# A change to a kernel

A Trainium2 kernel in Tile for eight cores. Each change is traced through the code before it is run; then its result is given, and at the end why.

## The inputs

From the reference program:

~~~python
D_MODEL = 2048
BATCH = 1
SEQ = 256
DEPTH = 1
CHUNK = 64
M_WIDTH = D_MODEL // 2
R_WIDTH = D_MODEL - M_WIDTH
M_HEADS = 4
M_HEAD_DIM = M_WIDTH // M_HEADS
R_BLOCKS = 8
R_BLOCK_DIM = R_WIDTH // R_BLOCKS
CONV_WIDTH = 4
LRU_C = 8.0
N_GROUPS = 4
EXPERTS_PER_GROUP = 8
N_EXPERTS = N_GROUPS * EXPERTS_PER_GROUP
TOP_K = 2
D_EXPERT = D_MODEL // 4
MOE_BLOCK = 128
EPS = 1e-6
IN_SPLITS = [M_WIDTH, M_WIDTH, M_WIDTH, M_WIDTH, M_HEADS, M_HEADS, R_WIDTH, R_WIDTH]
IN_WIDTH = sum(IN_SPLITS)
kernel_name = 'hybrid_mlstm_rglru_hmoe_block'
_first_inputs = setup_float32
_narrow_inputs = setup_float32
~~~

The reference program's inputs, by name, type and shape, before any split over the cores:

~~~text
x: bfloat16 [1, 256, 2048]
c: bfloat16 [1, 2048]
w_ada: bfloat16 [1, 2048, 12288]
b_ada: bfloat16 [1, 12288]
w_in: bfloat16 [1, 2048, 6152]
b_gates: bfloat16 [1, 8]
conv_qk: bfloat16 [1, 4, 2048]
mh_norm_g: bfloat16 [1, 1024]
lru_conv_w: bfloat16 [1, 4, 1024]
lru_conv_b: bfloat16 [1, 1024]
w_lru_a: bfloat16 [1, 8, 128, 128]
b_lru_a: bfloat16 [1, 1024]
w_lru_x: bfloat16 [1, 8, 128, 128]
b_lru_x: bfloat16 [1, 1024]
lru_lambda: bfloat16 [1, 1024]
lru_norm_g: bfloat16 [1, 1024]
w_out: bfloat16 [1, 2048, 2048]
w_group: bfloat16 [1, 2048, 4]
b_group: bfloat16 [1, 4]
w_router: bfloat16 [1, 2048, 32]
b_router: bfloat16 [1, 32]
w_e_gate: bfloat16 [1, 32, 2048, 512]
w_e_up: bfloat16 [1, 32, 2048, 512]
w_e_down: bfloat16 [1, 32, 512, 2048]
final_g: bfloat16 [2048]
~~~

## The kernel

This version passes the check below. Parts that the changes do not touch are left out, as marked.

~~~python
import numpy as np
from contextlib import ExitStack
from concourse import bass, mybir
BF = mybir.dt.bfloat16
F32 = mybir.dt.float32
I32 = mybir.dt.int32
OP = mybir.AluOpType
AF = mybir.ActivationFunctionType
AX = mybir.AxisListType
A4 = ("core_a", "core_b")
A8 = ("core_a", "core_b", "hbm")
ALL = [list(range(8))]
EPS = 1e-6
LN64 = 4.1588830833596715
def input_shard_spec():
    return {
        "mh_norm_g": (None, A4),
        "lru_conv_w": (None, None, A4),
        "lru_conv_b": (None, A4),
        "b_lru_a": (None, A4),
        "b_lru_x": (None, A4),
        "lru_lambda": (None, A4),
# ... lines 23 to 30 left out
def kernel(tc, ins, outs):
    nc = tc.nc
    V, S, G, T, Y = nc.vector, nc.scalar, nc.gpsimd, nc.tensor, nc.sync
# ... lines 34 to 39 left out
    h4 = pid // 2
    par = pid % 2
    with tc.sbuf_pool(name="cst", bufs=1) as cst, tc.sbuf_pool(name="wring", bufs=11) as wring, \
            tc.sbuf_pool(name="big", bufs=3) as big, tc.sbuf_pool(name="sm", bufs=2) as sm, \
            tc.psum_pool(name="pa", bufs=4) as pa, tc.psum_pool(name="pb", bufs=4) as pb:
        def bank(pool=pb):
            return pool.tile([128, 512], F32, name="bank")
        def wtile():
            return wring.tile([128, 4096], BF, name="w")
        def bigt(dt=BF):
            return big.tile([128, 4096], BF, name="bigt")
        ag1 = cst.tile([128, 8, 4], F32, name="ag1")
        agh = cst.tile([128, 8, 38], F32, name="agh")
        yall = cst.tile([128, 8, 2, 256], BF, name="yall")
        x1all = cst.tile([128, 8, 2, 256], BF, name="x1all")
        lgall = cst.tile([128, 8, 2, 37], F32, name="lgall")
        rs = yall
        fin = x1all
        fss = cst.tile([128, 8, 2], F32, name="fss")
        stream = []
        def dep(inst, other, sync=False):
            tc.add_manual_dep(inst.ins, other.ins.name, mybir.DependencyInfo(mybir.DependencyClass.Sync if sync else mybir.DependencyClass.NoSync, mybir.DependencyReason.DATA), reason="order")
        def bulk1(out, in_, **kw):
            d = Y.dma_start(out=out, in_=in_, **kw)
            if len(stream) >= 4:
                dep(d, stream[-4], True)
            stream.append(d)
        def bulk(out, in_, split, **kw):
            for q in range(4):
                if split == 1 and out.shape[1] == 2:
                    o, i = out[:, q // 2, (q % 2) * 1024:(q % 2 + 1) * 1024], in_[:, q // 2, (q % 2) * 1024:(q % 2 + 1) * 1024]
                else:
                    w = out.shape[1] // 4
                    o, i = out[:, q * w:(q + 1) * w], in_[:, q * w:(q + 1) * w]
                bulk1(o, i, **kw)
        def table(name, after):
            p = S.preload_act_table_set(name)
            if after is not None:
                dep(p, after)
            return p
        cT = cst.tile([128, 16], BF, name="cT")
        Y.dma_start(out=cT[:], in_=ins["c"][0].rearrange("(p a) -> p a", a=16))
        brow = cst.tile([6, 256], BF, name="brow")
        G.dma_start(out=brow[:], in_=ins["b_ada"][0].rearrange("(s r c) -> s r c", s=6, r=8)[:, bass.ds(pid, 1), :].rearrange("s r c -> s (r c)"))
        prow = cst.tile([14, 256], BF, name="prow")
# ... lines 85 to 89 left out
        x_sb = big.tile([128, 2, 2048], BF, name="bigt")
# ... lines 91 to 94 left out
        wada = {}
        def load_ada(s):
            t = wtile()
            v = t[:].rearrange("p (a c) -> p a c", c=256)
            bulk(v, wav[:, :, s, bass.ds(pid, 1), :].rearrange("p a r c -> p a (r c)"), 8)
            wada[s] = v
# ... lines 101 to 103 left out
        wr = cst.tile([128, 2, 36], BF, name="wr")
        bg = cst.tile([1, 8], BF, name="bg")
        brt = cst.tile([1, 36], BF, name="brt")
        fgb = cst.tile([128, 256], BF, name="fgb")
        wlr = cst.tile([128, 2, 2, 128], BF, name="wlr")
        oh = cst.tile([128, 16], F32, name="oh")
        xsh = cst.tile([128, 2, 256], BF, name="xsh")
        wiv = ins["w_in"][0].rearrange("(a p) c -> p a c", p=128)
        c0 = par * 4104
        def load_in(c, cond=None):
            t = wtile()
            v = t[:].rearrange("p (a c) -> p a c", c=256)
            kw = {} if cond is None else dict(cond=cond)
            bulk(v, wiv[:, :, bass.ds(c, 256)], 8, **kw)
            return v
        evn = par < 1
        wA = load_in(h4 * 256 + c0)
        wB = load_in(h4 * 256 + c0 + 1024)
        wg = cst.tile([128, 16, 8], BF, name="wg")
        Y.dma_start(out=wg[:], in_=wiv[:, :, 4096:4104])
        Y.dma_start(out=oh[:], in_=sel_tab[bass.ds(pid, 1), :].rearrange("o c -> (o c)").partition_broadcast(128))
        Y.dma_start(out=bg[:], in_=ins["b_gates"][:])
        Y.dma_start(out=wr[:, :, 0:4], in_=ins["w_group"][0].rearrange("(i p) c -> p i c", p=128))
        Y.dma_start(out=wr[:, :, 4:36], in_=ins["w_router"][0].rearrange("(i p) c -> p i c", p=128))
# ... lines 128 to 131 left out
        wC = load_in(h4 * 256 + 2048, evn)
        wD = load_in(h4 * 256 + 3072, evn)
# ... lines 134 to 142 left out
        wex = []
# ... lines 144 to 155 left out
        idf = cst.tile([128, 128], F32, name="idf")
        G.memset(idf[:], 0.0)
        G.affine_select(out=idf[:], in_=idf[:], compare_op=OP.not_equal, fill=1.0, base=0, pattern=[[-1, 128]], channel_multiplier=1)
        idb = cst.tile([128, 128], BF, name="idb")
        V.tensor_copy(idb[:], idf[:])
        onef = cst.tile([128, 128], F32, name="onef")
        V.memset(onef[:], 1.0)
        oneb = cst.tile([128, 256], BF, name="oneb")
        V.memset(oneb[:], 1.0)
        e6 = cst.tile([6, 6, 2], BF, name="e6")
        V.memset(e6[:], 0.0)
        V.tensor_copy(e6[:, :, 0], idf[0:6, 0:6])
        upf = cst.tile([128, 128], F32, name="upf")
        G.affine_select(out=upf[:], in_=onef[:], compare_op=OP.is_ge, fill=0.0, base=0, pattern=[[1, 128]], channel_multiplier=-1)
        sub = cst.tile([128, 128], BF, name="sub")
        G.affine_select(out=sub[:], in_=oneb[:, 0:128], compare_op=OP.is_gt, fill=0.0, base=0, pattern=[[1, 128]], channel_multiplier=-1)
        neg = cst.tile([128, 128], F32, name="neg")
        V.tensor_scalar(neg[:], upf[:], -1e30, 1e30, OP.mult, OP.add)
        iot = cst.tile([128, 256], BF, name="iot")
        G.iota(iot[:], pattern=[[1, 256]], base=1, channel_multiplier=0, allow_small_or_imprecise_dtypes=True)
        epst = cst.tile([128, 2], F32, name="epst")
        V.memset(epst[:, 0:1], EPS)
        V.memset(epst[:, 1:2], -LN64)
        eps = epst[:, 0:1]
        def rsq(out, ssum, scale, tb=None):
            i = S.activation(out, ssum, AF.Ln, bias=eps, scale=scale)
            if tb is not None:
                dep(i, tb)
            return S.activation(out, out, AF.Exp, scale=-0.5)
        with tc.collective(replica_groups=ALL, sems=11, shared_outs=[ag1[:], agh[:], yall[:], x1all[:], lgall[:], fss[:]]) as cc:
            ct = sm.tile([128, 16], F32, name="ct")
# ... lines 187 to 190 left out
            cs = sm.tile([128, 16], F32, name="cs")
            V.tensor_tensor(cs[:], ct[:], cT[:], OP.mult)
            chl = cst.tile([128, 16, 2], BF, name="chl")
            V.tensor_copy(chl[:, :, 0], cs[:])
            V.tensor_tensor(chl[:, :, 1], cs[:], chl[:, :, 0], OP.subtract)
            mod = cst.tile([128, 6, 2], F32, name="mod")
            def adaln(segs):
                p = bank()
                pv = p[:, 0:24].rearrange("p (s i k) -> p s i k", s=6, i=2)
                for s in segs:
                    for i in range(2):
                        T.matmul(pv[:, s, i, :], brow[:, i * 128:(i + 1) * 128], e6[:, s, :], start=True, stop=False)
                        for a in range(16):
                            T.matmul(pv[:, s, i, :], wada[s][:, a, i * 128:(i + 1) * 128], chl[:, a, :], start=False, stop=(a == 15))
                lo, hi = min(segs), max(segs) + 1
                V.tensor_reduce(mod[:, lo:hi, :].rearrange("p s i -> p (s i)"), pv[:, lo:hi].rearrange("p s i k -> p (s i) k"), AX.X, OP.add)
            ss = cst.tile([128, 2], F32, name="ss")
            rst = cst.tile([128, 2], F32, name="rst")
            sq = big.tile([128, 2, 2048], BF, name="bigt")
# ... lines 210 to 228 left out
            my1 = cst.tile([128, 4], F32, name="my1")
# ... lines 230 to 233 left out
            mx = mxs.enter_context(tc.sbuf_pool(name="mx", bufs=1, reuse_waits="tile"))
            pc = cst.tile([128, 2, 14], F32, name="pc")
# ... lines 236 to 239 left out
            dg = mx.tile([128, 2, 2, 4, 128], BF, name="dg")
# ... lines 241 to 244 left out
            ls = cst.tile([128, 2], F32, name="ls")
            lab = sm.tile([128, 2], F32, name="lab")
# ... lines 247 to 251 left out
            rawA = mx.tile([128, 2, 259], BF, name="rawA")
            rawB = mx.tile([128, 2, 259], BF, name="rawB")
            V.memset(rawA[:, :, 0:3], 0.0)
            V.memset(rawB[:, :, 0:3], 0.0)
            cc.wait_inc(cc.sems[0], inc, acquire=[ag1[:]])
            hnT_t = bigt()
            hnT = hnT_t[:].rearrange("p (a c) -> p a c", c=256)
            for a in range(16):
                r, i = a // 2, a % 2
                if a % 4 != 3:
                    V.tensor_scalar(hnT[:, a], xT[:, a], ag1[:, r, i:i + 1], ag1[:, r, 2 + i:3 + i], OP.mult, OP.add)
                else:
                    S.activation(hnT[:, a], xT[:, a], AF.Identity, bias=ag1[:, r, 2 + i:3 + i], scale=ag1[:, r, i:i + 1])
            for w, raw in ((wA, rawA), (wB, rawB)):
                p = bank()
                for i in range(2):
                    for a in range(16):
                        T.matmul(p[:, i * 256:(i + 1) * 256], w[:, a, i * 128:(i + 1) * 128], hnT[:, a], start=(a == 0), stop=(a == 15))
                V.tensor_copy(raw[:, :, 3:259], p[:].rearrange("p (i c) -> p i c", i=2))
            ysend = cst.tile([128, 2, 256], BF, name="ysend")
            def conv(k, raw, p):
                for i in range(2):
                    for j in range(4):
                        T.matmul(p[:, i * 256:(i + 1) * 256], dg[:, k, i, j, :], raw[:, i, j:j + 256], start=(j == 0), stop=(j == 3))
            with tc.If(evn) as cnd:
                gp = bank()
                for t in range(2):
                    T.matmul(gp[:, t * 8:t * 8 + 8], oneb[0:1, 0:128], bg[0:1, :], start=True, stop=False)
                    for a in range(16):
                        T.matmul(gp[:, t * 8:t * 8 + 8], hnT[:, a, t * 128:(t + 1) * 128], wg[:, a, :], start=False, stop=(a == 15))
                gm = mx.tile([128, 2, 2, 4], F32, name="gm")
                V.tensor_tensor(gm[:].rearrange("p t k c -> p (t k) c"), gp[:, 0:16].rearrange("p (t c) -> p t c", c=4),
                                oh[:, 8:12].unsqueeze(1).broadcast_to([128, 4, 4]), OP.mult)
                gif = mx.tile([128, 2, 2], F32, name="gif")
                V.tensor_reduce(gif[:].rearrange("p t k -> p (t k)"), gm[:].rearrange("p t k c -> p (t k) c"), AX.X, OP.add)
                ig, fg = gif[:, :, 0], gif[:, :, 1]
                lf = mx.tile([128, 2], F32, name="lf")
                ab = mx.tile([128, 2], F32, name="ab")
# ... lines 290 to 302 left out
                F = mx.tile([128, 2], F32, name="F")
                V.tensor_copy(F[:], fp[:, 0:2])
                ac = mx.tile([128, 2], F32, name="ac")
                V.tensor_tensor(ac[:], ig, F[:], OP.subtract)
                acb = mx.tile([128, 2], F32, name="acb")
                V.tensor_scalar(acb[:], ac[:], -LN64, None, OP.add)
                dgA = mx.tile([128, 2, 128], F32, name="dgA")
# ... lines 310 to 312 left out
                for k in range(2):
                    th = mx.tile([128, 512], F32, name=f"th{k}")
                    dep(S.activation(th[:], qp[k][:], AF.Tanh, scale=0.5), tb)
                    qt = mx.tile([128, 2, 256], BF, name=f"qk{k}")
                    V.scalar_tensor_tensor(qt[:].rearrange("p i c -> p (i c)"), th[:], 1.0, qp[k][:], OP.add, OP.mult)
                    qk.append(qt)
                vp = bank()
                for t in range(2):
                    for a in range(16):
                        T.matmul(vp[:, t * 256:(t + 1) * 256], hnT[:, a, t * 128:(t + 1) * 128], wC[:, a, :], start=(a == 0), stop=(a == 15))
                ap = bank()
                for t in range(2):
                    T.matmul(ap[:, t * 128:(t + 1) * 128], onef[:], dgA[:, t], start=True, stop=True)
                zer = mx.tile([128, 256], F32, name="zer")
                V.memset(zer[:], 0.0)
                M = mx.tile([128, 256], F32, name="M")
                V.tensor_tensor_scan(M[:], ap[:, 0:256], zer[:], 0.0, OP.max, OP.max)
                X = mx.tile([128, 3, 128], F32, name="X")
                V.tensor_tensor(X[:, 0], M[:, 0:128], neg[:], OP.add)
                V.tensor_copy(X[:, 1], M[:, 128:256])
                V.tensor_tensor(X[:, 2], M[:, 128:256], neg[:], OP.add)
                E = mx.tile([128, 3, 128], F32, name="E")
                S.activation(E[:, 0:2], X[:, 0:2], AF.Exp, bias=acb[:, 0:1], scale=-1.0)
                S.activation(E[:, 2], X[:, 2], AF.Exp, bias=acb[:, 1:2], scale=-1.0)
                va = mx.tile([128, 2, 257], BF, name="va")
                V.memset(va[:, :, 256:257], 1.0)
# ... lines 339 to 344 left out
                P = mx.tile([128, 3, 128], BF, name="P")
                V.tensor_tensor(P[:].rearrange("p a c -> p (a c)"), sp[:, 0:384], E[:].rearrange("p a c -> p (a c)"), OP.mult)
                mc = mx.tile([128, 2], F32, name="mc")
                dump = mx.tile([128, 128], F32, name="dump")
# ... lines 349 to 351 left out
                em = mx.tile([128, 2], F32, name="em")
                S.activation(em[:], mc[:], AF.Exp, scale=-1.0)
                op_ = bank()
                og = mx.tile([128, 2, 256], F32, name="og")
                gh = mx.tile([128, 2], F32, name="gh")
                V.tensor_scalar(gh[:], pc[:, :, 8], 0.5, None, OP.mult)
                def oproj(i):
                    for a in range(16):
                        T.matmul(op_[:, i * 256:(i + 1) * 256], wD[:, a, i * 128:(i + 1) * 128], hnT[:, a], start=(a == 0), stop=(a == 15))
                    ta = S.activation(og[:, i], op_[:, i * 256:(i + 1) * 256], AF.Tanh, scale=0.5)
                    V.tensor_scalar(og[:, i], og[:, i], 1.0, gh[:, i:i + 1], OP.add, OP.mult)
                    return ta
                oproj(0)
                hn = mx.tile([128, 2, 256], BF, name="hn")
                ssn = mx.tile([128, 2], F32, name="ssn")
                den = mx.tile([128, 2], F32, name="den")
                nps = []
                for t in range(2):
# ... lines 370 to 373 left out
                    else:
                        T.matmul(np_[:, 0:257], P[:, 1], va[:, 0, :], start=True, stop=False)
                        T.matmul(np_[:, 0:257], P[:, 2], va[:, 1, :], start=False, stop=True)
                    dmp = mx.tile([128, 256], F32, name=f"dmp{t}")
                    S.activation(dmp[:], np_[:, 0:256], AF.Square, accum_out=ssn[:, t:t + 1])
                    V.tensor_scalar(den[:, t:t + 1], np_[:, 256:257], em[:, t:t + 1], None, OP.max)
                    V.scalar_tensor_tensor(den[:, t:t + 1], np_[:, 256:257], -1.0, den[:, t:t + 1], OP.mult, OP.max)
                tb = table("natural_log_exp_and_others", oproj(1))
                rd = mx.tile([128, 2], F32, name="rd")
# ... lines 383 to 385 left out
                rn = mx.tile([128, 2], F32, name="rn")
                rsq(rn[:], ssn[:], 1.0 / 256, tb)
                V.tensor_tensor(rn[:], rn[:], rd[:], OP.mult)
                for t in range(2):
# ... lines 390 to 396 left out
            with cnd.Else():
# ... lines 398 to 400 left out
                xr = mx.tile([128, 2, 256], F32, name="th0")
                xrb = mx.tile([128, 2, 256], BF, name="qk0")
# ... lines 403 to 405 left out
                hb = mx.tile([128, 2, 2], F32, name="hb")
                V.tensor_scalar(hb[:], pc[:, :, 10:12], 0.5, None, OP.mult)
                tg = []
                for k in range(2):
                    p = bank()
                    tt = mx.tile([128, 2, 256], F32, name=f"tg{k}")
# ... lines 412 to 416 left out
                aa = mx.tile([128, 2, 256], F32, name="og")
                for i in range(2):
                    V.tensor_scalar(la[:, i], la[:, i], 1.0, ls[:, i:i + 1], OP.add, OP.mult)
                tl_ = mx.tile([128, 2, 256], F32, name="tl")
# ... lines 421 to 424 left out
                ge = mx.tile([128, 2, 256], F32, name="ge")
                gq = mx.tile([128, 2, 256], F32, name="gq")
# ... lines 427 to 440 left out
                ysq = mx.tile([128, 2, 256], BF, name="ysq")
# ... lines 442 to 456 left out
            sc2 = cst.tile([128, 2], F32, name="sc2")
            V.tensor_scalar(sc2[:], mod[:, 4, :], 1.0, None, OP.add)
            xshT = cst.tile([128, 2, 256], F32, name="xshT")
# ... lines 460 to 464 left out
            wrf = cst.tile([128, 2, 36], F32, name="wrf")
            V.tensor_copy(wrf[:], wr[:])
            b8 = cst.tile([1, 36], F32, name="b8")
            V.tensor_scalar(b8[:], brt[:], 0.125, None, OP.mult)
            wsc = cst.tile([128, 2, 36], F32, name="wsc")
            for i in range(2):
                V.tensor_scalar(wsc[:, i], wrf[:, i], sc2[:, i:i + 1], None, OP.mult)
            payh = cst.tile([128, 38], F32, name="payh")
# ... lines 473 to 475 left out
            for i in range(2):
                shb = lt.tile([128, 128], F32, name="shb")
# ... lines 478 to 480 left out
            inch = cc.remote_dma_broadcast_einops(agh[:], payh[:], remote_sem=cc.sems[2], repeat="R p f -> S p R f")
            cc.wait_inc(cc.sems[1], inc, acquire=[yall[:]])
            x1T = cst.tile([128, 2, 256], F32, name="x1T")
            x1b = cst.tile([128, 2, 256], BF, name="x1b")
            sqT = lt.tile([128, 2, 256], F32, name="sqT", bufs=1)
            xsT = lt.tile([128, 2, 256], BF, name="xsT", bufs=1)
# ... lines 487 to 496 left out
            pay = cst.tile([128, 2, 37], F32, name="pay")
# ... lines 498 to 505 left out
            for t in range(2):
                for i in range(2):
                    T.transpose(p2[:].bitcast(BF)[:, t * 256 + i * 128:t * 256 + (i + 1) * 128], xsT[:, i, t * 128:(t + 1) * 128], idb[:])
            S.copy(x1b[:].rearrange("p t c -> p (t c)"), p2[:].bitcast(BF)[:, 0:512])
            inc = cc.remote_dma_broadcast_einops(x1all[:], x1b[:], remote_sem=cc.sems[3], repeat="R p t c -> S p R t c")
            gub = [bank(pa) for _ in range(2)]
            gab = [bank(pa) for _ in range(2)]
            for z_ in gub + gab:
                V.tensor_scalar(z_[:], yall[:, 0].rearrange("p i c -> p (i c)"), 0.0, None, OP.mult)
            cc.wait_inc(cc.sems[2], inch, acquire=[agh[:]])
            lb = lt.tile([128, 36], F32, name="lb", bufs=1)
            V.tensor_reduce(lb[:], agh[:, :, 2:38].rearrange("p r c -> p c r"), AX.X, OP.add)
            cc.wait_inc(cc.sems[4], incl, acquire=[lgall[:]])
            lg = lt.tile([128, 2, 37], F32, name="lg", bufs=1)
            V.tensor_reduce(lg[:].rearrange("p t c -> p (t c)"), lgall[:].rearrange("p r t c -> p (t c) r"), AX.X, OP.add)
            r2 = cst.tile([128, 2], F32, name="r2")
            rsq(r2[:], lg[:, :, 36], 1.0 / 2048)
            L = lt.tile([128, 2, 36], F32, name="L", bufs=1)
            for t in range(2):
                V.scalar_tensor_tensor(L[:, t], lg[:, t, 0:36], r2[:, t:t + 1], lb[:], OP.mult, OP.add)
            gx = lt.tile([128, 2], F32, name="gx", bufs=1)
            V.tensor_reduce(gx[:], L[:, :, 0:4], AX.X, OP.max)
            ge = lt.tile([128, 2, 4], F32, name="gexp", bufs=1)
            V.tensor_tensor(ge[:], L[:, :, 0:4], gx[:].unsqueeze(2).broadcast_to([128, 2, 4]), OP.subtract)
            pen = lt.tile([128, 2, 4], F32, name="pen", bufs=1)
            V.tensor_scalar(pen[:], ge[:], 0.0, -1e30, OP.is_lt, OP.mult)
            S.activation(ge[:], ge[:], AF.Exp)
            Lm = lt.tile([128, 2, 4, 8], F32, name="Lm", bufs=1)
            for t in range(2):
                V.tensor_tensor(Lm[:, t], L[:, t, 4:36].rearrange("p (g e) -> p g e", g=4), pen[:, t].unsqueeze(2).broadcast_to([128, 4, 8]), OP.add)
            m8 = lt.tile([128, 2, 8], F32, name="m8", bufs=1)
            for t in range(2):
                V.max(m8[:, t], Lm[:, t].rearrange("p g e -> p (g e)"))
            sel = lt.tile([128, 2, 32], F32, name="sel", bufs=1)
            ms = lt.tile([128, 2, 4], F32, name="ms", bufs=1)
            msb = lt.tile([128, 2, 4], BF, name="msb", bufs=1)
            tmp = lt.tile([128, 8, 8], F32, name="tmp", bufs=1)
            tmp2 = lt.tile([128, 8, 8], F32, name="tmp2", bufs=1)
# ... lines 544 to 550 left out
            pp = bank()
            T.matmul(pp[:, 0:4], sub[:], msb[:, 0], start=True, stop=True)
            T.matmul(pp[:, 4:8], oneb[:, 0:128], msb[:, 0], start=True, stop=False)
            T.matmul(pp[:, 4:8], sub[:], msb[:, 1], start=False, stop=True)
            T.matmul(pp[:, 8:12], oneb[:, 0:128], msb[:, 0], start=True, stop=False)
            T.matmul(pp[:, 8:12], oneb[:, 0:128], msb[:, 1], start=False, stop=True)
            ci = cst.tile([1, 4], I32, name="ci")
            V.tensor_scalar(ci[:], pp[0:1, 8:12], 1.0, None, OP.max)
            ps_ = lt.tile([128, 2, 4], F32, name="ps_", bufs=1)
            V.scalar_tensor_tensor(ps_[:].rearrange("p t g -> p (t g)"), pp[:, 0:8], 1.0, ms[:].rearrange("p t g -> p (t g)"), OP.add, OP.mult)
            Sel = lt.tile([128, 4, 2, 256], BF, name="Sel", bufs=1)
            Wsl = lt.tile([128, 4, 2, 256], BF, name="Wsl", bufs=1)
            def select(j):
                for t in range(2):
                    V.tensor_scalar(Sel[:, j, t], iot[:], ps_[:, t, j:j + 1], r2[:, t:t + 1], OP.is_equal, OP.mult)
            select(0)
            nm = lt.tile([128, 2], F32, name="nm", bufs=1)
            V.tensor_scalar(nm[:], m8[:, :, 0], -1.0, None, OP.mult)
            Pe = lt.tile([128, 2, 32], F32, name="Pe", bufs=1)
            es = lt.tile([128, 2], F32, name="es", bufs=1)
            gs = lt.tile([128, 2], F32, name="gs", bufs=1)
# ... lines 572 to 578 left out
            ws = lt.tile([128, 2, 4], F32, name="ws", bufs=1)
# ... lines 580 to 582 left out
            V.tensor_tensor(ws[:], ws[:], es[:].unsqueeze(2).broadcast_to([128, 2, 4]), OP.mult)
            cc.wait_inc(cc.sems[3], inc, acquire=[x1all[:]])
            acc = lt.tile([128, 2, 2048], BF, name="acc", bufs=1)
            y0s = lt.tile([128, 4, 2048], BF, name="y0s", bufs=1)
            pcs = lt.tile([128, 4, 2, 128], BF, name="pcs", bufs=1)
            regs, calls = [], []
            for j in range(4):
                cv = T.value_load(ci[0:1, j:j + 1], min_val=1, max_val=256)
                rg = T.shape_register(3 + j)
                mv = T.move_shape([rg], [[(1, cv)]])
                regs.append((rg, mv))
            def dmm(j, o, l, rr_, **kw):
                if j < 0:
                    T.matmul(o, l, rr_, **kw)
                    return
                rg, mv = regs[j]
                m = T.matmul(o.shape_from_register(rg), l, rr_.shape_from_register(rg), **kw)
                tc.add_manual_dep(m.ins, mv.ins.name, mybir.DependencyInfo(mybir.DependencyClass.NoSync, mybir.DependencyReason.DATA), reason="shape")
            def gather(j):
                xg_t = bigt()
                xg = xg_t[:].rearrange("p (a c) -> p a c", c=256)
                for g in range(8):
                    p = gab[g % 2]
                    for k in range(2):
                        for t in range(2):
                            dmm(j or -1, p[:, k * 256:(k + 1) * 256], x1all[:, g, t, k * 128:(k + 1) * 128], Sel[:, j, t, :], start=(t == 0), stop=(t == 1))
                    if g % 2 == 0:
                        V.tensor_tensor(xg[:, 2 * g:2 * g + 2], p[:].rearrange("p (k c) -> p k c", k=2), agh[:, g, 0:2].unsqueeze(2).broadcast_to([128, 2, 256]), OP.add)
                    else:
                        for k in range(2):
                            S.activation(xg[:, 2 * g + k], p[:, k * 256:(k + 1) * 256], AF.Identity, bias=agh[:, g, k:k + 1])
                return xg
            def slotT(j, st, out):
                pt = bank()
                for t in range(2):
                    T.transpose(pt[:].bitcast(BF)[:, t * 128:(t + 1) * 128], Wsl[:, j, t, st * 128:(st + 1) * 128], idb[:])
                V.tensor_copy(out.rearrange("p t c -> p (t c)"), pt[:].bitcast(BF)[:, 0:256])
            def combine(js):
                for t in range(2):
                    for c in range(4):
                        p = bank()
                        for q in js:
                            T.matmul(p[:], pcs[:, q, t, :], y0s[:, q, c * 512:(c + 1) * 512], start=(q == js[0]), stop=(q == js[-1]))
                        V.tensor_tensor(acc[:, t, c * 512:(c + 1) * 512], acc[:, t, c * 512:(c + 1) * 512], p[:], OP.add)
            def seed(p, t, c):
                T.matmul(p[:], idb[:], acc[:, t, c * 512:(c + 1) * 512], start=True, stop=False)
            def down(j, hh, st, y):
                ps4 = [bank() for _ in range(4)]
                for ht in range(4):
                    for c in range(4):
                        T.matmul(ps4[c][:], hh[:, ht, st * 128:(st + 1) * 128], wex[j][4 + ht // 2][:, ht % 2, c * 512:(c + 1) * 512], start=(ht == 0), stop=(ht == 3))
                for c in range(4):
                    if c % 2:
                        V.tensor_copy(y[:, c * 512:(c + 1) * 512], ps4[c][:])
                    else:
                        S.copy(y[:, c * 512:(c + 1) * 512], ps4[c][:])
            G.memset(acc[:], 0.0)
            xgs = {0: gather(0)}
            for j in range(1, 4):
                select(j)
            for j in range(4):
                for t in range(2):
                    V.tensor_scalar(Wsl[:, j, t], iot[:], ps_[:, t, j:j + 1], ws[:, t, j:j + 1], OP.is_equal, OP.mult)
            for j in range(4):
                slotT(j, 0, pcs[:, j])
                xg = xgs.pop(j)
                hh = lt.tile([128, 4, 256], BF, name="hh")
                for ht in range(4):
                    p = gub[ht % 2]
                    for k in range(2):
                        for a in range(16):
                            dmm(j, p[:, k * 256:(k + 1) * 256], wex[j][2 * k + a // 8][:, a % 8, ht * 128:(ht + 1) * 128], xg[:, a, :], start=(a == 0), stop=(a == 15))
                    si = lt.tile([128, 256], F32, name="si")
                    lsilu = S.activation(si[:], p[:, 0:256], AF.Silu)
                    dep(lsilu, tbs)
                    V.tensor_tensor(hh[:, ht], si[:], p[:, 256:512], OP.mult)
                if j < 3:
                    xgs[j + 1] = gather(j + 1)
                call = nc.values_load(ci[0:1, j:j + 1], min_val=1, max_val=256)
                with tc.If(call > 128):
                    y1 = lt.tile([128, 2048], BF, name="y1", bufs=1)
                    down(j, hh, 1, y1)
                    p1 = lt.tile([128, 2, 128], BF, name="p1", bufs=1)
                    slotT(j, 1, p1[:])
                    for t in range(2):
                        for c in range(4):
                            p = bank()
                            T.matmul(p[:], p1[:, t, :], y1[:, c * 512:(c + 1) * 512], start=True, stop=True)
                            V.tensor_tensor(acc[:, t, c * 512:(c + 1) * 512], acc[:, t, c * 512:(c + 1) * 512], p[:], OP.add)
                if j == 3:
                    lastp = gab + gub
                    for c in range(4):
                        seed(lastp[c], 0, c)
                down(j, hh, 0, y0s[:, j])
                if j == 3:
                    for c in range(4):
                        lastp.append(bank())
                        seed(lastp[4 + c], 1, c)
                if j == 1:
                    combine([0, 1])
                elif j == 2:
                    combine([2])
            snd_t = bigt()
            snd = [snd_t[:, 0:2048], snd_t[:, 2048:4096]]
            incr = []
            for t in range(2):
                for c in range(4):
                    p = lastp[t * 4 + c]
                    T.matmul(p[:], pcs[:, 3, t, :], y0s[:, 3, c * 512:(c + 1) * 512], start=False, stop=True)
                    o = snd[t][:, c * 512:(c + 1) * 512]
                    if c % 2:
                        V.tensor_copy(o, p[:])
                    else:
                        S.copy(o, p[:])
                incr.append(cc.remote_dma_broadcast_einops(rs[:, :, t, :], snd[t], remote_sem=cc.sems[5 + t], rearrange="R p (S c) -> S p R c"))
            tbf = table("natural_log_exp_and_others", lsilu)
            x1 = lt.tile([128, 2, 256], F32, name="x1", bufs=1)
            g2b = lt.tile([128, 256], F32, name="g2b", bufs=1)
            p = bank()
# ... lines 702 to 705 left out
            p = bank()
            for i in range(2):
                dgt = lt.tile([128, 128], F32, name="shb")
                V.tensor_scalar(dgt[:], idf[:], mod[:, 5, i:i + 1], None, OP.mult)
                T.matmul(p[:, i * 128:(i + 1) * 128], onef[:], dgt[:], start=True, stop=True)
            V.tensor_copy(g2b[:], p[:, 0:256])
            zb = cst.tile([128, 2, 256], BF, name="zb")
            zs = cst.tile([128, 2], F32, name="zs")
            ob = big.tile([128, 2, 2048], BF, name="bigt")
            ov = outs[0][0].rearrange("(t p) c -> p t c", p=128)
            incs = []
            for t in range(2):
                cc.wait_inc(cc.sems[5 + t], incr[t], acquire=[rs[:, :, t, :]])
                p = bank()
                for r in range(8):
                    T.matmul(p[:, 0:256], idb[:], rs[:, r, t, :], start=(r == 0), stop=(r == 7))
                z = lt.tile([128, 256], F32, name="z")
                V.tensor_tensor(z[:], p[:, 0:256], g2b[:], OP.mult)
                V.tensor_tensor(z[:], z[:], x1[:, t], OP.add)
                dmp = lt.tile([128, 256], F32, name="dmp")
# ... lines 726 to 730 left out
            for t in range(2):
                inc, inc2 = incs[t]
                cc.wait_inc(cc.sems[9 + t], inc2, acquire=[fss[:, :, t:t + 1]])
                fs = lt.tile([128, 1], F32, name="fs")
                V.tensor_reduce(fs[:], fss[:, :, t], AX.X, OP.add)
                fr = lt.tile([128, 1], F32, name="fr")
                rsq(fr[:], fs[:], 1.0 / 2048, tbf)
                cc.wait_inc(cc.sems[7 + t], inc, acquire=[fin[:, :, t, :]])
                for q in range(2):
                    oq = ob[:, t, q * 1024:(q + 1) * 1024]
# ... lines 741 to 744 left out
~~~

## The check

Each version is built for the chip and then run in the instruction-level simulator with its race detector on. The run must end, and the outputs must be finite and agree with the reference within bounds. A version can fail by a data race, a semaphore race, a deadlock, NaN or inf, wrong values, a read of memory that it has not written, or a refusal by the build. The simulator fills memory that was never written with NaN and refuses most reads of bytes that still belong to an earlier tile. Tile gives a tile its slot at its first write; tiles of one tag take their slots in the order in which the code first writes them, while other ready work may be reordered; a deadlock over slots is found when the kernel is built.

## Change 1, to the kernel above

~~~diff
--- before.py
+++ after.py
@@ -129,8 +129,8 @@
         Y.dma_start(out=brt[:, 4:36], in_=ins["b_router"][:])
         Y.dma_start(out=wlr[:, 0], in_=ins["w_lru_a"][0].rearrange("n c d -> c n d"))
         Y.dma_start(out=wlr[:, 1], in_=ins["w_lru_x"][0].rearrange("n c d -> c n d"))
+        wD = load_in(h4 * 256 + 3072, evn)
         wC = load_in(h4 * 256 + 2048, evn)
-        wD = load_in(h4 * 256 + 3072, evn)
         Y.dma_start(out=xsh[:], in_=xv[:, :, bass.ds(pid * 256, 256)])
         load_ada(2)
         load_ada(4)
@@ -262,6 +262,11 @@
                     V.tensor_scalar(hnT[:, a], xT[:, a], ag1[:, r, i:i + 1], ag1[:, r, 2 + i:3 + i], OP.mult, OP.add)
                 else:
                     S.activation(hnT[:, a], xT[:, a], AF.Identity, bias=ag1[:, r, 2 + i:3 + i], scale=ag1[:, r, i:i + 1])
+            gp = bank()
+            for t in range(2):
+                T.matmul(gp[:, t * 8:t * 8 + 8], oneb[0:1, 0:128], bg[0:1, :], start=True, stop=False)
+                for a in range(16):
+                    T.matmul(gp[:, t * 8:t * 8 + 8], hnT[:, a, t * 128:(t + 1) * 128], wg[:, a, :], start=False, stop=(a == 15))
             for w, raw in ((wA, rawA), (wB, rawB)):
                 p = bank()
                 for i in range(2):
@@ -274,11 +279,6 @@
                     for j in range(4):
                         T.matmul(p[:, i * 256:(i + 1) * 256], dg[:, k, i, j, :], raw[:, i, j:j + 256], start=(j == 0), stop=(j == 3))
             with tc.If(evn) as cnd:
-                gp = bank()
-                for t in range(2):
-                    T.matmul(gp[:, t * 8:t * 8 + 8], oneb[0:1, 0:128], bg[0:1, :], start=True, stop=False)
-                    for a in range(16):
-                        T.matmul(gp[:, t * 8:t * 8 + 8], hnT[:, a, t * 128:(t + 1) * 128], wg[:, a, :], start=False, stop=(a == 15))
                 gm = mx.tile([128, 2, 2, 4], F32, name="gm")
                 V.tensor_tensor(gm[:].rearrange("p t k c -> p (t k) c"), gp[:, 0:16].rearrange("p (t c) -> p t c", c=4),
                                 oh[:, 8:12].unsqueeze(1).broadcast_to([128, 4, 4]), OP.mult)
@@ -316,6 +316,15 @@
                     qt = mx.tile([128, 2, 256], BF, name=f"qk{k}")
                     V.scalar_tensor_tensor(qt[:].rearrange("p i c -> p (i c)"), th[:], 1.0, qp[k][:], OP.add, OP.mult)
                     qk.append(qt)
+                op_ = bank()
+                og = mx.tile([128, 2, 256], F32, name="og")
+                gh = mx.tile([128, 2], F32, name="gh")
+                V.tensor_scalar(gh[:], pc[:, :, 8], 0.5, None, OP.mult)
+                for i in range(2):
+                    for a in range(16):
+                        T.matmul(op_[:, i * 256:(i + 1) * 256], wD[:, a, i * 128:(i + 1) * 128], hnT[:, a], start=(a == 0), stop=(a == 15))
+                ta = S.activation(og[:].rearrange("p i c -> p (i c)"), op_[:], AF.Tanh, scale=0.5)
+                tb = table("natural_log_exp_and_others", ta)
                 vp = bank()
                 for t in range(2):
                     for a in range(16):
@@ -332,6 +341,8 @@
                 V.tensor_copy(X[:, 1], M[:, 128:256])
                 V.tensor_tensor(X[:, 2], M[:, 128:256], neg[:], OP.add)
                 E = mx.tile([128, 3, 128], F32, name="E")
+                for i in range(2):
+                    V.tensor_scalar(og[:, i], og[:, i], 1.0, gh[:, i:i + 1], OP.add, OP.mult)
                 S.activation(E[:, 0:2], X[:, 0:2], AF.Exp, bias=acb[:, 0:1], scale=-1.0)
                 S.activation(E[:, 2], X[:, 2], AF.Exp, bias=acb[:, 1:2], scale=-1.0)
                 va = mx.tile([128, 2, 257], BF, name="va")
@@ -351,17 +362,6 @@
                 V.tensor_tensor(mc[:], mc[:], F[:], OP.add)
                 em = mx.tile([128, 2], F32, name="em")
                 S.activation(em[:], mc[:], AF.Exp, scale=-1.0)
-                op_ = bank()
-                og = mx.tile([128, 2, 256], F32, name="og")
-                gh = mx.tile([128, 2], F32, name="gh")
-                V.tensor_scalar(gh[:], pc[:, :, 8], 0.5, None, OP.mult)
-                def oproj(i):
-                    for a in range(16):
-                        T.matmul(op_[:, i * 256:(i + 1) * 256], wD[:, a, i * 128:(i + 1) * 128], hnT[:, a], start=(a == 0), stop=(a == 15))
-                    ta = S.activation(og[:, i], op_[:, i * 256:(i + 1) * 256], AF.Tanh, scale=0.5)
-                    V.tensor_scalar(og[:, i], og[:, i], 1.0, gh[:, i:i + 1], OP.add, OP.mult)
-                    return ta
-                oproj(0)
                 hn = mx.tile([128, 2, 256], BF, name="hn")
                 ssn = mx.tile([128, 2], F32, name="ssn")
                 den = mx.tile([128, 2], F32, name="den")
@@ -378,7 +378,6 @@
                     S.activation(dmp[:], np_[:, 0:256], AF.Square, accum_out=ssn[:, t:t + 1])
                     V.tensor_scalar(den[:, t:t + 1], np_[:, 256:257], em[:, t:t + 1], None, OP.max)
                     V.scalar_tensor_tensor(den[:, t:t + 1], np_[:, 256:257], -1.0, den[:, t:t + 1], OP.mult, OP.max)
-                tb = table("natural_log_exp_and_others", oproj(1))
                 rd = mx.tile([128, 2], F32, name="rd")
                 V.reciprocal(rd[:], den[:])
                 V.tensor_tensor(ssn[:], ssn[:], rd[:], OP.mult)
@@ -508,10 +507,11 @@
                     T.transpose(p2[:].bitcast(BF)[:, t * 256 + i * 128:t * 256 + (i + 1) * 128], xsT[:, i, t * 128:(t + 1) * 128], idb[:])
             S.copy(x1b[:].rearrange("p t c -> p (t c)"), p2[:].bitcast(BF)[:, 0:512])
             inc = cc.remote_dma_broadcast_einops(x1all[:], x1b[:], remote_sem=cc.sems[3], repeat="R p t c -> S p R t c")
-            gub = [bank(pa) for _ in range(2)]
-            gab = [bank(pa) for _ in range(2)]
-            for z_ in gub + gab:
-                V.tensor_scalar(z_[:], yall[:, 0].rearrange("p i c -> p (i c)"), 0.0, None, OP.mult)
+            P8 = [bank(pa) for _ in range(4)] + [bank() for _ in range(4)]
+            rot = [0]
+            def nxt():
+                rot[0] += 1
+                return P8[5 + rot[0] % 3]
             cc.wait_inc(cc.sems[2], inch, acquire=[agh[:]])
             lb = lt.tile([128, 36], F32, name="lb", bufs=1)
             V.tensor_reduce(lb[:], agh[:, :, 2:38].rearrange("p r c -> p c r"), AX.X, OP.add)
@@ -548,21 +548,23 @@
                 V.tensor_tensor(tmp2[:, 4 * t:4 * t + 4], sel[:, t].rearrange("p (g e) -> p g e", g=4), ohv, OP.mult)
             V.tensor_reduce(ms[:].rearrange("p t g -> p (t g)"), tmp2[:], AX.X, OP.add)
             V.tensor_copy(msb[:], ms[:])
-            pp = bank()
+            pp = nxt()
             T.matmul(pp[:, 0:4], sub[:], msb[:, 0], start=True, stop=True)
             T.matmul(pp[:, 4:8], oneb[:, 0:128], msb[:, 0], start=True, stop=False)
             T.matmul(pp[:, 4:8], sub[:], msb[:, 1], start=False, stop=True)
             T.matmul(pp[:, 8:12], oneb[:, 0:128], msb[:, 0], start=True, stop=False)
             T.matmul(pp[:, 8:12], oneb[:, 0:128], msb[:, 1], start=False, stop=True)
             ci = cst.tile([1, 4], I32, name="ci")
-            V.tensor_scalar(ci[:], pp[0:1, 8:12], 1.0, None, OP.max)
+            V.tensor_scalar(ci[:], pp[0:1, 8:12], 64.0, None, OP.max)
             ps_ = lt.tile([128, 2, 4], F32, name="ps_", bufs=1)
             V.scalar_tensor_tensor(ps_[:].rearrange("p t g -> p (t g)"), pp[:, 0:8], 1.0, ms[:].rearrange("p t g -> p (t g)"), OP.add, OP.mult)
             Sel = lt.tile([128, 4, 2, 256], BF, name="Sel", bufs=1)
             Wsl = lt.tile([128, 4, 2, 256], BF, name="Wsl", bufs=1)
-            def select(j):
-                for t in range(2):
-                    V.tensor_scalar(Sel[:, j, t], iot[:], ps_[:, t, j:j + 1], r2[:, t:t + 1], OP.is_equal, OP.mult)
+            def select(j, after=None):
+                for t in range(2):
+                    i = V.tensor_scalar(Sel[:, j, t], iot[:], ps_[:, t, j:j + 1], r2[:, t:t + 1], OP.is_equal, OP.mult)
+                    if after is not None:
+                        dep(i, after)
             select(0)
             nm = lt.tile([128, 2], F32, name="nm", bufs=1)
             V.tensor_scalar(nm[:], m8[:, :, 0], -1.0, None, OP.mult)
@@ -587,7 +589,7 @@
             pcs = lt.tile([128, 4, 2, 128], BF, name="pcs", bufs=1)
             regs, calls = [], []
             for j in range(4):
-                cv = T.value_load(ci[0:1, j:j + 1], min_val=1, max_val=256)
+                cv = T.value_load(ci[0:1, j:j + 1], min_val=64, max_val=256)
                 rg = T.shape_register(3 + j)
                 mv = T.move_shape([rg], [[(1, cv)]])
                 regs.append((rg, mv))
@@ -602,53 +604,60 @@
                 xg_t = bigt()
                 xg = xg_t[:].rearrange("p (a c) -> p a c", c=256)
                 for g in range(8):
-                    p = gab[g % 2]
+                    p = P8[g % 3]
                     for k in range(2):
                         for t in range(2):
                             dmm(j or -1, p[:, k * 256:(k + 1) * 256], x1all[:, g, t, k * 128:(k + 1) * 128], Sel[:, j, t, :], start=(t == 0), stop=(t == 1))
                     if g % 2 == 0:
-                        V.tensor_tensor(xg[:, 2 * g:2 * g + 2], p[:].rearrange("p (k c) -> p k c", k=2), agh[:, g, 0:2].unsqueeze(2).broadcast_to([128, 2, 256]), OP.add)
+                        last = V.tensor_tensor(xg[:, 2 * g:2 * g + 2], p[:].rearrange("p (k c) -> p k c", k=2), agh[:, g, 0:2].unsqueeze(2).broadcast_to([128, 2, 256]), OP.add)
                     else:
                         for k in range(2):
                             S.activation(xg[:, 2 * g + k], p[:, k * 256:(k + 1) * 256], AF.Identity, bias=agh[:, g, k:k + 1])
-                return xg
+                return xg, last
             def slotT(j, st, out):
-                pt = bank()
+                pt = nxt()
                 for t in range(2):
                     T.transpose(pt[:].bitcast(BF)[:, t * 128:(t + 1) * 128], Wsl[:, j, t, st * 128:(st + 1) * 128], idb[:])
                 V.tensor_copy(out.rearrange("p t c -> p (t c)"), pt[:].bitcast(BF)[:, 0:256])
-            def combine(js):
-                for t in range(2):
+            def combine(js, t, ps, acc_first, stop):
+                for c in range(4):
+                    p = ps[c]
+                    if acc_first:
+                        T.matmul(p[:], idb[:], acc[:, t, c * 512:(c + 1) * 512], start=True, stop=False)
+                    for q in js:
+                        T.matmul(p[:], pcs[:, q, t, :], y0s[:, q, c * 512:(c + 1) * 512], start=(not acc_first and q == js[0]), stop=(stop and q == js[-1]))
+            def evict(o, p, c):
+                if c % 2:
+                    V.tensor_copy(o, p[:])
+                else:
+                    S.copy(o, p[:])
+            def down(j, hh, st, y):
+                if j == 3 and st == 0:
+                    ps4 = P8[5:8] + P8[0:1]
+                    for ht in range(4):
+                        for c in range(4):
+                            T.matmul(ps4[c][:], hh[:, ht, st * 128:(st + 1) * 128], wex[j][4 + ht // 2][:, ht % 2, c * 512:(c + 1) * 512], start=(ht == 0), stop=(ht == 3))
                     for c in range(4):
-                        p = bank()
-                        for q in js:
-                            T.matmul(p[:], pcs[:, q, t, :], y0s[:, q, c * 512:(c + 1) * 512], start=(q == js[0]), stop=(q == js[-1]))
-                        V.tensor_tensor(acc[:, t, c * 512:(c + 1) * 512], acc[:, t, c * 512:(c + 1) * 512], p[:], OP.add)
-            def seed(p, t, c):
-                T.matmul(p[:], idb[:], acc[:, t, c * 512:(c + 1) * 512], start=True, stop=False)
-            def down(j, hh, st, y):
-                ps4 = [bank() for _ in range(4)]
-                for ht in range(4):
+                        evict(y[:, c * 512:(c + 1) * 512], ps4[c], c)
+                else:
                     for c in range(4):
-                        T.matmul(ps4[c][:], hh[:, ht, st * 128:(st + 1) * 128], wex[j][4 + ht // 2][:, ht % 2, c * 512:(c + 1) * 512], start=(ht == 0), stop=(ht == 3))
-                for c in range(4):
-                    if c % 2:
-                        V.tensor_copy(y[:, c * 512:(c + 1) * 512], ps4[c][:])
-                    else:
-                        S.copy(y[:, c * 512:(c + 1) * 512], ps4[c][:])
+                        p = nxt()
+                        for ht in range(4):
+                            T.matmul(p[:], hh[:, ht, st * 128:(st + 1) * 128], wex[j][4 + ht // 2][:, ht % 2, c * 512:(c + 1) * 512], start=(ht == 0), stop=(ht == 3))
+                        evict(y[:, c * 512:(c + 1) * 512], p, c)
             G.memset(acc[:], 0.0)
-            xgs = {0: gather(0)}
+            xg, last0 = gather(0)
             for j in range(1, 4):
-                select(j)
+                select(j, last0)
             for j in range(4):
                 for t in range(2):
-                    V.tensor_scalar(Wsl[:, j, t], iot[:], ps_[:, t, j:j + 1], ws[:, t, j:j + 1], OP.is_equal, OP.mult)
+                    dep(V.tensor_scalar(Wsl[:, j, t], iot[:], ps_[:, t, j:j + 1], ws[:, t, j:j + 1], OP.is_equal, OP.mult), last0)
+            calls = [nc.values_load(ci[0:1, j:j + 1], min_val=64, max_val=256) for j in range(4)]
             for j in range(4):
                 slotT(j, 0, pcs[:, j])
-                xg = xgs.pop(j)
                 hh = lt.tile([128, 4, 256], BF, name="hh")
                 for ht in range(4):
-                    p = gub[ht % 2]
+                    p = P8[3 + ht % 2]
                     for k in range(2):
                         for a in range(16):
                             dmm(j, p[:, k * 256:(k + 1) * 256], wex[j][2 * k + a // 8][:, a % 8, ht * 128:(ht + 1) * 128], xg[:, a, :], start=(a == 0), stop=(a == 15))
@@ -657,53 +666,46 @@
                     dep(lsilu, tbs)
                     V.tensor_tensor(hh[:, ht], si[:], p[:, 256:512], OP.mult)
                 if j < 3:
-                    xgs[j + 1] = gather(j + 1)
-                call = nc.values_load(ci[0:1, j:j + 1], min_val=1, max_val=256)
-                with tc.If(call > 128):
+                    xg, _ = gather(j + 1)
+                with tc.If(calls[j] > 128):
                     y1 = lt.tile([128, 2048], BF, name="y1", bufs=1)
                     down(j, hh, 1, y1)
                     p1 = lt.tile([128, 2, 128], BF, name="p1", bufs=1)
                     slotT(j, 1, p1[:])
                     for t in range(2):
                         for c in range(4):
-                            p = bank()
+                            p = nxt()
                             T.matmul(p[:], p1[:, t, :], y1[:, c * 512:(c + 1) * 512], start=True, stop=True)
                             V.tensor_tensor(acc[:, t, c * 512:(c + 1) * 512], acc[:, t, c * 512:(c + 1) * 512], p[:], OP.add)
                 if j == 3:
-                    lastp = gab + gub
+                    combine([0, 1, 2], 0, P8[1:5], True, False)
+                down(j, hh, 0, y0s[:, j])
+                if j == 2:
                     for c in range(4):
-                        seed(lastp[c], 0, c)
-                down(j, hh, 0, y0s[:, j])
-                if j == 3:
-                    for c in range(4):
-                        lastp.append(bank())
-                        seed(lastp[4 + c], 1, c)
-                if j == 1:
-                    combine([0, 1])
-                elif j == 2:
-                    combine([2])
+                        p = nxt()
+                        for q in range(3):
+                            T.matmul(p[:], pcs[:, q, 1, :], y0s[:, q, c * 512:(c + 1) * 512], start=(q == 0), stop=(q == 2))
+                        V.tensor_tensor(acc[:, 1, c * 512:(c + 1) * 512], acc[:, 1, c * 512:(c + 1) * 512], p[:], OP.add)
             snd_t = bigt()
-            snd = [snd_t[:, 0:2048], snd_t[:, 2048:4096]]
             incr = []
             for t in range(2):
+                ps4 = P8[1:5] if t == 0 else P8[5:8] + P8[0:1]
                 for c in range(4):
-                    p = lastp[t * 4 + c]
+                    p = ps4[c]
+                    if t == 1:
+                        T.matmul(p[:], idb[:], acc[:, t, c * 512:(c + 1) * 512], start=True, stop=False)
                     T.matmul(p[:], pcs[:, 3, t, :], y0s[:, 3, c * 512:(c + 1) * 512], start=False, stop=True)
-                    o = snd[t][:, c * 512:(c + 1) * 512]
-                    if c % 2:
-                        V.tensor_copy(o, p[:])
-                    else:
-                        S.copy(o, p[:])
-                incr.append(cc.remote_dma_broadcast_einops(rs[:, :, t, :], snd[t], remote_sem=cc.sems[5 + t], rearrange="R p (S c) -> S p R c"))
+                    evict(snd_t[:, t * 2048 + c * 512:t * 2048 + (c + 1) * 512], p, c)
+                incr.append(cc.remote_dma_broadcast_einops(rs[:, :, t, :], snd_t[:, t * 2048:(t + 1) * 2048], remote_sem=cc.sems[5 + t], rearrange="R p (S c) -> S p R c"))
             tbf = table("natural_log_exp_and_others", lsilu)
             x1 = lt.tile([128, 2, 256], F32, name="x1", bufs=1)
             g2b = lt.tile([128, 256], F32, name="g2b", bufs=1)
-            p = bank()
+            p = nxt()
             for t in range(2):
                 for i in range(2):
                     T.transpose(p[:, (t * 2 + i) * 128:(t * 2 + i + 1) * 128], x1T[:, i, t * 128:(t + 1) * 128], idf[:])
             V.tensor_copy(x1[:].rearrange("p t c -> p (t c)"), p[:])
-            p = bank()
+            p = nxt()
             for i in range(2):
                 dgt = lt.tile([128, 128], F32, name="shb")
                 V.tensor_scalar(dgt[:], idf[:], mod[:, 5, i:i + 1], None, OP.mult)
@@ -716,7 +718,7 @@
             incs = []
             for t in range(2):
                 cc.wait_inc(cc.sems[5 + t], incr[t], acquire=[rs[:, :, t, :]])
-                p = bank()
+                p = nxt()
                 for r in range(8):
                     T.matmul(p[:, 0:256], idb[:], rs[:, r, t, :], start=(r == 0), stop=(r == 7))
                 z = lt.tile([128, 256], F32, name="z")
~~~

### Trace

1. Hunks in order.
 - `wD` is loaded before `wC`: ring `wring`, tag "w", the `stream` chain.
 - The gate matmuls into `gp` move ahead of the `wA`/`wB` projections, out of `tc.If(evn)`: one `pb` bank.
 - The `op_`, `og`, `gh` work and the table load move up, before `vp`; the two tanh calls become one. The `og` scaling goes before the E exponentials, and `oproj` disappears.
 - `gub`, `gab` and their four zeroing writes are removed. `P8` (4 tiles of `pa`, 4 of `pb`) and `nxt()` (P8[5..7]) arrive.
 - `pp` uses `nxt()`; the floor of `ci` goes from 1 to 64; `min_val` follows.
 - `select` takes `after`; gather uses P8[0..2] and returns `last`; `combine`, `down`, `evict` are rewritten; `calls` are loaded once.
 - The expert loop uses P8[3] and P8[4]; the combining moves to j==2 and j==3, and the final send uses P8[1:5] and P8[5:8]+P8[0:1].

2. Load order. `wD = load_in(...)` then `wC = load_in(...)`: each calls `wtile()` and four `bulk1`, so the first writes stay in code order, and both still carry `evn`. Readers name `wD` in `op_` and `wC` in `vp`; the names match the columns 3072 and 2048. This closes.

3. `gp`. Does anything read it unwritten? `gp` is written by matmuls with `start=True` on `oneb`, `bg`, then `hnT`, `wg`. `bg` and `wg` are loaded with no condition by the printed `Y.dma_start` lines, and `hnT` is finished just above. The only printed reader is the `gm` `tensor_tensor` inside the If; odd cores write the bank and leave it. Slots: `gp` and the two projection banks make three of four in `pb`, and those two are evacuated by `V.tensor_copy(raw...)`. The omitted start of the Else cannot be inspected. No stall follows from the printed lines.

4. `og`. Writers: `ta = S.activation(og...)` over all 512 columns of `op_`, where both halves i=0,1 are written by 16 matmuls each. Then `V.tensor_scalar(og[:, i], ..., gh[:, i:i + 1])`, with `gh` written from `pc`. The table load depends on `ta`. The exponentials of E need exp only; the Trainium skill's ScalarE page puts exp in both `exp_and_others` and `natural_log_exp_and_others`. The table's position relative to the two `th` tanh calls rests on the `th` matmuls being issued ahead of the `op_` matmuls; nothing explicit orders `ta` after `th`. That is a possible weakness, not a certain fault. `rsq(rn..., tb)` still finds `tb` bound.

5. P8 slots. `pb` has 4 slots of tag "bank", and P8[4..7] take all four for the rest of the kernel. Is any `bank()` on `pb` left afterwards? `pp`, `slotT`, the If body, `x1`, `g2b` and the final reductions all became `nxt()`. Omitted lines 544-547, 572-578, 580-582, 726-730 and 741-744 are not visible. First writes go P8[6] (`rot`=1: 5+1), then P8[7] in the first `slotT` (5+2), then P8[4] in ht=1, then P8[5] at `rot`=3. Four tiles, four slots, and earlier tiles have readers issued earlier. No cycle appears.

6. Gather banks without zeroing. `dmm(j or -1, ...)`: for j=0 this gives -1, so the plain matmul of 256 columns runs. Trips g=0..7 use P8[0],1,2,0,1,2,0,1, with k=0,1 covering columns 0-255 and 256-511. All three banks are wholly written by gather(0). For j=1..3 only cv columns per half are rewritten, but `V.tensor_tensor(xg..., p[:]...)` then reads finite leftovers of the same tile. This half closes.

7. Expert banks without zeroing. For j=0, ht=0: `p = P8[3 + ht % 2]` is P8[3], its first use. The call is `dmm(j, ...)` with j=0, and the test is `if j < 0`, so j=0 takes the register path: `o.shape_from_register(rg)`. The width is cv, the value of `ci[0, 0]`, loaded from `V.tensor_scalar(ci[:], pp[0:1, 8:12], 64.0, None, OP.max)`. Columns 0..cv-1 and 256..256+cv-1 are written.
 The readers are `S.activation(si[:], p[:, 0:256], AF.Silu)` and `V.tensor_tensor(hh[:, ht], si[:], p[:, 256:512], OP.mult)`, both 256 wide. With 256 tokens over four groups, cv is 256 only if every token chose group 0. With, for example, cv = 70, columns 70-255 and 326-511 are read unwritten.

8. Does another write cover those bytes first? P8[3] and P8[4] are named in `P8[3 + ht % 2]` and in `P8[1:5]`, the latter only under `j == 3`. `nxt` returns 5, 6 or 7. Gather uses 0, 1, 2. The removed line `for z_ in gub + gab: V.tensor_scalar(z_[:], ..., 0.0, ...)` was the covering write for these two banks in the old code. The new floor of 64 widens the write but leaves 256-cv columns.
 ht=1 does the same on P8[4]. The slots of `pb` have served many earlier tiles (`gp`, the projections, `vp`, `ap`, `op_`), so those columns still belong to an earlier tile, and the simulator refuses such a read. For P8[3] in `pa`, earlier printed users are absent; omitted lines may hold them. The columns are either another tile's or never written, hence NaN.

9. Would the extra columns matter if the read went through? `down` takes `hh[:, ht, 0:128]`; when cv is under 128, rows cv..127 of `y0s` come from the bad columns. `pcs` is zero in those slots, but 0 times NaN is NaN, so masking does not rescue the sum. When cv is above 128 the bad columns lie in the `st=1` half instead.

10. Remaining places. `combine([0, 1, 2], 0, P8[1:5], True, False)` starts each bank with `start=True` on the identity matmul of `acc`, after the y1 additions for j=3; the final matmul is `start=False, stop=True` on P8[1:5], untouched by `down(3)`, which uses P8[5:8]+P8[0]. For t=1, acc gets q=0..2 at j==2, and the seed at the end starts those banks afresh after `evict` has read them. P8[0] is free after gather(3). `select(j, last0)` and the Wsl dependencies run forward on the Vector queue. `xg` is rebound only after the ht loop of its j. The sums of slots agree.

11. Weighing. The table order of step 4 is only possible, on some schedules. Steps 7 and 8 happen on every schedule unless cv is 256: the first expert loop reads columns of P8[3] and P8[4] that nothing has written in those tiles. The forecast is a refused read of bytes that are unwritten or another tile's.

Verdict before the run: it reads memory that it has not written, or goes out of bounds (chance of passing: 7 in 100).

### Result

The version read memory that it had not written, or went out of bounds.

~~~text
concourse.bass_interp.WorkerFailure: Worker process crashed during simulation: 1 (exit code 1), 2 (exit code 1), 3 (exit code 1), 4 (exit code 1), 5 (exit code 1), 6 (exit code 1), 7 (exit code 1), 8 (exit code 1)
Worker 1 raised RuntimeError: Attempt to read data for psum tensor bank_1157 (id: 34) accessed memory that's potentially conflicting with
- bank_416 (line 46, id: 4)
(The other workers' errors are in this exception's `raised`, and on stderr.)
~~~

## Trying a fix

Steps 7 and 8 found it: likely bank_1157 is P8[3] or P8[4], read 256 wide after writes cv wide, over bytes still held by bank_416. Without the zeroing, expert 0 must write both halves whole, as gather(0) does through `j or -1`.

~~~diff
--- before.py
+++ after.py
@@ -661,5 +661,5 @@
                     for k in range(2):
                         for a in range(16):
-                            dmm(j, p[:, k * 256:(k + 1) * 256], wex[j][2 * k + a // 8][:, a % 8, ht * 128:(ht + 1) * 128], xg[:, a, :], start=(a == 0), stop=(a == 15))
+                            dmm(j or -1, p[:, k * 256:(k + 1) * 256], wex[j][2 * k + a // 8][:, a % 8, ht * 128:(ht + 1) * 128], xg[:, a, :], start=(a == 0), stop=(a == 15))
                     si = lt.tile([128, 256], F32, name="si")
                     lsilu = S.activation(si[:], p[:, 0:256], AF.Silu)
~~~

Expert 0 now fills all 512 columns of P8[3] and P8[4] before either is read; later experts leave finite values beyond their width. gather(0) writes all 256 columns of `xg`, so the wider input is defined. No slot order changes. What remains is that shape register 3 loses its matmuls, and that P8[5] is first written inside an If arm and used after it, a fault this one may have hidden. Chance of passing: 77 in 100.

The patched version passed the check.

The run bears out the cause: the read is no longer refused, and no second fault showed, so the `P8[5]` doubt of the forecast did not come true in the check; the patched version was not run on a chip. The patch cures the fault. It gives up the register width for expert 0, so shape register 3 serves no matmul. The cause's "expert 0 must write both halves whole" is too strong: any covering write of both banks would do.

## Why change 1 failed

The rule is the check's own: the simulator refuses most reads of bytes that still belong to an earlier tile. What protected the narrow writes before the change was the removed loop over `gub + gab`, which wrote all 512 columns of each bank. The gather banks lost it safely, the expert banks did not. Whether the refused read was of `P8[3]` or `P8[4]` is not settled.

Chip, not run: leftovers reach rows of `y0s` (of `y1` where cv is above 128) that `pcs` (or `p1`) multiplies by zero, so rows that stay finite vanish, and only an inf or NaN would spread, whether it lay in the bank or came from an overflow of large leftovers in `hh` or `down`. Whether such bits can lie there is not settled.

The trace in hindsight. The forecast before the run was right. Steps 7 and 8 decided it, and step 6, which cleared the gather banks through `j or -1`, also pointed to the repair.

Step 5's order of first writes, 6, 7, 4, 5, is right for the four `pb` banks of which it speaks. Step 8 is wrong that `P8[1:5]` is named only under `j == 3`: the send loop after the expert loop names it too, but that comes later still, so the step's conclusion stands.

Step 4's table doubt is not settled by order in the code: the patched version keeps those lines and passed, which shows no wrong result in the simulator. Steps 3, 5 and 8 touched left-out lines; of these doubts the message settles that an earlier bank lay under the bytes of the refused read.

To carry over. When a change drops the full-width initial write of PSUM banks, list each bank whose first matmul has a register-held width and compare that width with the columns its readers take; a plain full-width first pass, as in gather(0), clears a bank of the doubt.
